# A change to a kernel

A Trainium2 kernel in raw Bass. Each change is traced through the code before it is run; then its result is given, and at the end why.

## The inputs

From the reference program:

~~~python
D_MODEL = 1024
BATCH = 1
SEQ = 1024
DEPTH = 1
PLE_DIM = 256
BLOCK = 128
EPS = 1e-6
ROPE_THETA = 10000.0
RET_HEADS = 4
RET_DK = 128
RET_DV = 128
RET_QKW = RET_HEADS * RET_DK
RET_VW = RET_HEADS * RET_DV
SGU_GROUPS = 4
SGU_GROUP_CH = 128
SGU_WIDTH = SGU_GROUPS * SGU_GROUP_CH
ATT_HEADS = 8
ATT_KV_HEADS = 2
ATT_DH = 64
ATT_GROUP = ATT_HEADS // ATT_KV_HEADS
ATT_QW = ATT_HEADS * ATT_DH
ATT_KVW = ATT_KV_HEADS * ATT_DH
WINDOW = 128
NEG_INF = -1e30
PEER_HEADS = 8
PEER_KEYS = 128
PEER_EXPERTS = PEER_KEYS * PEER_KEYS
PEER_QDIM = 256
PEER_TOPK = 16
IN_WIDTHS = (RET_QKW, RET_QKW, RET_VW, RET_VW,
             SGU_WIDTH, SGU_WIDTH,
             ATT_QW, ATT_KVW, ATT_KVW,
             D_MODEL, D_MODEL, D_MODEL)
D_IN = sum(IN_WIDTHS)
kernel_name = 'hybrid_retention_sgu_swa_peer_encoder'
_drawn_inputs = setup_inputs
def setup_inputs(seed: int = 0) -> dict:
    key = jax.random.key(seed)
    ks = jax.random.split(key, 26)
    nrm = lambda k, shp, sc: jax.random.normal(k, shp, jnp.float32) * sc
    gain = lambda k, shp: 1.0 + 0.05 * jax.random.normal(k, shp, jnp.float32)
    base_decay = jnp.log(2.0 ** (5.0 + jnp.arange(RET_HEADS, dtype=jnp.float32)) - 1.0)
    return {
        'x': nrm(ks[0], (BATCH, SEQ, D_MODEL), 1.0),
        'p': nrm(ks[1], (DEPTH, BATCH, SEQ, PLE_DIM), 1.0),
        'norm_mix': gain(ks[2], (DEPTH, D_MODEL)),
        'w_in': nrm(ks[3], (DEPTH, D_MODEL, D_IN), D_MODEL ** -0.5),
        'ret_decay': base_decay[None, None, :] + nrm(ks[4], (DEPTH, 2, RET_HEADS), 0.1),
        'ret_norm': gain(ks[5], (DEPTH, RET_VW)),
        'sgu_ln_g': gain(ks[6], (DEPTH, SGU_WIDTH)),
        'sgu_ln_b': nrm(ks[7], (DEPTH, SGU_WIDTH), 0.05),
        'sgu_w': nrm(ks[8], (DEPTH, SGU_GROUPS, BLOCK, BLOCK), BLOCK ** -0.5),
        'sgu_b': 1.0 + nrm(ks[9], (DEPTH, SGU_GROUPS, BLOCK), 0.1),
        'att_q_norm': gain(ks[10], (DEPTH, ATT_DH)),
        'att_k_norm': gain(ks[11], (DEPTH, ATT_DH)),
        'att_sink': nrm(ks[12], (DEPTH, ATT_HEADS), 0.5),
        'w_proj_ret': nrm(ks[13], (DEPTH, RET_VW, D_MODEL), RET_VW ** -0.5),
        'w_proj_sgu': nrm(ks[14], (DEPTH, SGU_WIDTH, D_MODEL), SGU_WIDTH ** -0.5),
        'w_proj_att': nrm(ks[15], (DEPTH, ATT_QW, D_MODEL), ATT_QW ** -0.5),
        'w_out': nrm(ks[16], (DEPTH, D_MODEL, D_MODEL), D_MODEL ** -0.5),
        'norm_ffn': gain(ks[17], (DEPTH, D_MODEL)),
        'peer_wq': nrm(ks[18], (DEPTH, D_MODEL, PEER_HEADS * PEER_QDIM), D_MODEL ** -0.5),
        'peer_keys': nrm(ks[19], (DEPTH, PEER_HEADS, 2, PEER_KEYS, PEER_QDIM // 2), (PEER_QDIM // 2) ** -0.5),
        'peer_u': nrm(ks[20], (DEPTH, PEER_EXPERTS, D_MODEL), D_MODEL ** -0.5),
        'peer_v': nrm(ks[21], (DEPTH, PEER_EXPERTS, D_MODEL), PEER_HEADS ** -0.5),
        'norm_ple': gain(ks[22], (DEPTH, D_MODEL)),
        'ple_gate': nrm(ks[23], (DEPTH, D_MODEL, D_MODEL), D_MODEL ** -0.5),
        'ple_proj': nrm(ks[24], (DEPTH, PLE_DIM, D_MODEL), PLE_DIM ** -0.5),
    }
def setup_inputs(seed=0):
    import zlib
    import numpy as np
    out = dict(_drawn_inputs(seed))
    spreads = {}
    factors = {'att_q_norm': 6.827, 'att_k_norm': 6.717, 'att_sink': 8.0, 'norm_ple': 6.931}
    for name, (base, spread) in spreads.items():
        noise = np.random.default_rng([zlib.crc32(name.encode()), seed]).standard_normal(out[name].shape)
        drawn = base * np.exp(spread * noise) if base else spread * noise
        out[name] = __import__('jax').numpy.asarray(drawn.astype(out[name].dtype))
    for name, factor in factors.items():
        out[name] = (out[name] * factor).astype(out[name].dtype)
    return out
~~~

## The kernel

This version passes the check below. Parts that the changes do not touch are left out, as marked.

~~~python
from contextlib import ExitStack
import numpy as np
import concourse.bass as bass
from concourse import mybir
from concourse.alu_op_type import AluOpType as ALU
F32 = mybir.dt.float32
BF16 = mybir.dt.bfloat16
U32 = mybir.dt.uint32
ACT = mybir.ActivationFunctionType
AX = mybir.AxisListType
P = 128
S, D = 1024, 1024
T = S // P
DC = D // P
# ... lines 15 to 19 left out
AH, AKV, AD = 8, 2, 64
AW, AKW = AH * AD, AKV * AD
WIN = 3 * P
NEG = -1e30
PH, PK, PC, TOPK = 8, 128, 128, 16
NSEL = PH * TOPK
CAND = TOPK * TOPK
PLE = 256
HB = 512
# ... lines 29 to 33 left out
class Semaphores:
    def __init__(self):
        self.taken = []
    def new(self, nc, name):
        self.taken.append((name, nc.alloc_semaphore(name)))
        return self.taken[-1][1]
    def prime(self, nc):
        for name, semaphore in self.taken:
# ... lines 42 to 50 left out
        self.eng, self.sem, self.n = eng, sem, 0
# ... lines 52 to 69 left out
def matmuls(pe, out, pairs):
    for n, (lhsT, rhs) in enumerate(pairs):
        last = pe.matmul(out, lhsT, rhs, start=(n == 0), stop=(n == len(pairs) - 1))
    return last
# ... lines 74 to 83 left out
class Decays:
# ... lines 85 to 97 left out
    def loaded(self, eng):
        eng.wait_ge(self.Z["params_in"], 16 * len(self.loads))
# ... lines 100 to 134 left out
def keys_stage(nc, A, R, X):
    NW = 2 * RW + 2 * AKW
    with ExitStack() as ctx:
        sem = lambda n: R["semaphores"].new(nc, "k_" + n)
        sb = lambda n, s: ctx.enter_context(nc.sbuf_tensor("k_" + n, s, F32))
        pb = lambda n, s: ctx.enter_context(nc.psum_tensor("k_" + n, s, F32))
# ... lines 141 to 165 left out
        def _(sp):
            def tile(t, more):
                if more:
                    sp.wait_ge(Z["xs_ready"], t + 1 + FIRST)
                    sp.dma_start(x[:], A["x"][t + 1]).then_inc(x_in, 16)
# ... lines 171 to 176 left out
                sp.dma_start(R["w_branches"][:, t, :], A["w_branches_kept"][t]).then_inc(next_w_in, 16)
                if more:
                    sp.wait_ge(Z["ka_ready"], t + 1 + FIRST)
                    sp.dma_start(tab[:], A["rotary"][t + 1]).then_inc(tab_in, 16)
            sp.dma_start(x[:], A["x"][0]).then_inc(x_in, 16)
            decays.load(sp)
            sp.dma_start(w[:, :, 0:RW], A["w_keys"][:, :, 0:RW]).then_inc(wk_in, 16)
            sp.dma_start(w[:, :, RW:2 * RW], A["w_keys"][:, :, RW:2 * RW]).then_inc(wv_in, 16)
            sp.dma_start(tab[:], A["rotary"][0]).then_inc(tab_in, 16)
            sp.dma_start(w[:, :, 2 * RW:NW], A["w_keys"][:, :, 2 * RW:NW]).then_inc(wa_in, 16)
            sp.dma_start(gain[:], A["att_k_norm"].partition_broadcast(P)).then_inc(gain_in, 16)
# ... lines 188 to 192 left out
        def _(act):
# ... lines 194 to 225 left out
        def _(dve):
# ... lines 227 to 281 left out
        def _(pe):
# ... lines 283 to 288 left out
            def tile(t, more):
# ... lines 290 to 312 left out
                for h in range(RH):
                    hs = slice(h * P, (h + 1) * P)
# ... lines 315 to 318 left out
                for h in range(RH):
                    hs = slice(h * P, (h + 1) * P)
# ... lines 321 to 328 left out
def branches_stage(nc, A, R, X):
    Q_A, Q_R, G_R = (n * HB for n in range(KEPT))
    with ExitStack() as ctx:
        sem = lambda n: R["semaphores"].new(nc, "b_" + n)
        sb = lambda n, s: ctx.enter_context(nc.sbuf_tensor("b_" + n, s, F32))
        pb = lambda n: ctx.enter_context(nc.psum_tensor("b_" + n, [P, HB], F32))
# ... lines 335 to 345 left out
        pt = sb("pt", [P, 2, WIN])
        yt = sb("yt", [P, 2 * RW])
        p0, p1, p2, p3, p4, p5, p6, p7 = (pb(f"p{n}") for n in range(8))
        tab_in, kt_in, v_in, mask_in, yt_out = (sem(n) for n in ("tab_in", "kt_in", "v_in", "mask_in", "yt_out"))
        xnt_in, late_in, gain_in = sem("xnt_in"), sem("late_in"), sem("gain_in")
# ... lines 351 to 355 left out
        Z = {n: sem(n) for n in names}
# ... lines 357 to 363 left out
        def _(sp):
            def load(t):
                sp.wait_ge(Z["gr_done"], t + FIRST)
                sp.dma_start(xnt[:], X["xnt"][t].rearrange("p (c n) -> p c n", c=DC)).then_inc(xnt_in, 16)
                sp.wait_ge(Z["qr_ready"], t + FIRST)
                sp.wait_ge(Z["qa_ready"], t + FIRST)
                sp.dma_start(tab[:], A["rotary"][t]).then_inc(tab_in, 16)
# ... lines 371 to 375 left out
                sp.dma_start(mask[:], A["window_mask"][t]).then_inc(mask_in, 16)
# ... lines 377 to 381 left out
            sp.dma_start(gain[:], A["att_q_norm"].partition_broadcast(P)).then_inc(gain_in, 16)
            sp.dma_start(R["ring"][:], A["w_late"][0:2].rearrange("n p c -> p n c")).then_inc(late_in, 16)
            for i, t in enumerate(GROUPS[0]):
                sp.dma_start(R["xt"][:, i, :], X["xnt"][t]).then_inc(late_in, 16)
# ... lines 386 to 394 left out
        def _(pe):
# ... lines 396 to 429 left out
            def tile(t, before):
# ... lines 431 to 446 left out
                cut(G_R, p2, range(DC // 2, DC)).then_inc(Z["gr_done"], 1)
# ... lines 448 to 462 left out
                for h in range(RH):
                    hs = slice(h * P, (h + 1) * P)
# ... lines 465 to 473 left out
                for out, done, left, right in ((p5, "inner_done", st, lambda hs: v[:, hs]), (p6, "cross_b_done", qt, lambda hs: R["state_b"][:, t + 1, hs]),
# ... lines 475 to 479 left out
                    for h in range(RH):
                        hs = slice(h * P, (h + 1) * P)
# ... lines 482 to 494 left out
        def _(act):
# ... lines 496 to 532 left out
        def _(dve):
# ... lines 534 to 624 left out
GROUPS = ((0, 1), (2, 3, 4), (5, 6, 7))
PAIRS = T * NSEL // 2
HEAD_PAIRS = TOPK // 2
RING = 4
# ... lines 629 to 631 left out
TENSOR_ROWS = 2 * ((1, 3, 5, 7),) + 3 * ((1, 3, 5, 6, 7),) + 3 * ((1, 2, 3, 5, 6, 7),)
ACCS = 3
PLE_TILES = ((0, 1), (2, 3, 4, 5, 6, 7))
PROLOGUE_US = 6.5
def on_tensor(r):
# ... lines 637 to 643 stand in the diff
class Plan:
    def __init__(self):
        self.jobs, self.chunks, self.last_job = [], [], {}
        self.n_y = 0
        self.of = {}
# ... lines 649 to 656 left out
    def add(self, key, kind, us, pa=0, pb=0, chunk=None, n_chunks=0, **at):
        job = Job(kind, us, key, pa, pb, chunk, n_chunks, **at)
        self.jobs.append(job)
        self.of[(kind, *key)] = job
        return job
    def count(self):
        self.jobs.sort(key=lambda job: job.slot)
        self.at = [[] for _ in range(self.n_slots)]
        n_pa = n_pb = 0
        for job in self.jobs:
            job.pa, n_pa = tuple(range(n_pa, n_pa + job.n_pa)), n_pa + job.n_pa
            job.pb, n_pb = tuple(range(n_pb, n_pb + job.n_pb)), n_pb + job.n_pb
# ... lines 669 to 674 stand in the diff
        return first
    def group(self, g):
        tiles = GROUPS[g]
        k = len(tiles)
        for kind, first in (("vs", 0), ("us", 2)):
            c = self.take("w_late", first, first + 1)
            for i in range(k):
                self.add((g, i), kind, 6.9, pa=1, chunk=c, n_chunks=2, g=g, i=i)
        for n in range(UNITS):
            c = self.take("w_late", 4 + 3 * n, 5 + 3 * n)
            for i in range(k):
                self.add((g, n, i), "gate", 6.9, pa=1, chunk=c, n_chunks=2, g=g, n=n, i=i)
# ... lines 687 to 693 left out
            for i in range(k):
                self.add((g, n, i), "proj", 3.5, pb=1, chunk=c, n_chunks=1, g=g, n=n, i=i)
        for i in range(k):
            self.add((g, i), "turn", 1.8, pb=2, g=g, i=i)
        for half in range(2):
            c = self.take("w_late", 22 + 2 * half, 23 + 2 * half)
            for i in range(k):
                self.add((g, half, i), "out", 6.9, pb=1, chunk=c, n_chunks=2, g=g, half=half, i=i)
        for i in range(k):
            self.add((g, i), "xt", 1.8, pb=2, g=g, i=i)
# ... lines 704 to 718 left out
    def earliest(self, job):
        if job.kind == "mix":
            return self.of["vs", job.g, job.i].slot + 4
        if job.kind == "yst":
            return self.of["mix", job.g, job.i].slot + 2
        if job.kind == "vs" and job.g == 1:
            return self.of["query", 0, 4 * len(GROUPS[0]) - 1].slot + 6
        if job.kind == "xt":
            return self.of["out", job.g, 1, job.i].slot + (6 if job.g else 3)
        return 0
    def place(self):
        slot, used = 0, 0.0
        jobs = iter([job for job in self.jobs if job.t is None])
        start = self.of["score", 0, 1]
        for job in jobs:
            if used >= PROLOGUE_US or job.kind == "xt":
# ... lines 735 to 738 left out
            used += job.us
            if job is start:
                break
        self.first = slot + 2
        rest = list(jobs)
        us, at = 0.0, float(self.first)
        of_group = [sum(job.us for job in rest if job.g == g) for g in range(len(GROUPS))]
        rate = [PROLOGUE_US] + [0.0] * (len(GROUPS) - 1)
        begin = self.first + of_group[0] / PROLOGUE_US
        for g in range(1, len(GROUPS)):
            end = self.first + GROUPS[g][0] * NSEL // 2 - 2 * HEAD_PAIRS - 8
            rate[g] = of_group[g] / (end - begin)
            begin = self.first + len(PLE_TILES[0]) * NSEL // 2 + 8
        for job in rest:
# ... lines 753 to 762 stand in the diff
        for t in tiles:
            self.add((t,), "hturn", 1.8, pb=2, t=t)
            for half in range(2):
                self.add((t, half), "pproj", 1.8, pb=1, t=t, half=half)
            for half in range(2):
                self.add((t, half), "pgate", 6.9, pa=1, chunk=c + 2 * half, n_chunks=2, t=t, half=half)
    def place_ple(self):
        free = 0
        for t in range(T):
            queries = [job.slot for job in self.jobs if job.kind == "query" and job.g <= (t not in PLE_TILES[0]) + 1]
            slot = max(self.first + (t + 1) * NSEL // 2, max(queries) + 12, free)
# ... lines 774 to 781 stand in the diff
        ready = lambda q: self.of["scored", self.order[q][0], self.order[q][1] // 2].slot + 1
        def put(slot, q, part):
            assert slot >= ready(q), (slot, q, ready(q))
            self.parts[slot].append((q, part))
            self.part_slot[q, part] = slot
# ... lines 787 to 792 left out
def late_stage(nc, A, R, X):
    plan = Plan()
    with ExitStack() as ctx:
        sem = lambda n: R["semaphores"].new(nc, "l_" + n)
        sb = lambda n, s, d=F32: ctx.enter_context(nc.sbuf_tensor("l_" + n, s, d))
        psum = lambda n, s: ctx.enter_context(nc.psum_tensor("l_" + n, s, F32))
# ... lines 799 to 801 left out
        xt = R["xt"]
        yt = sb("yt", [P, 2 * K * RW])
        merged = sb("merged", [P, K, D])
        ht, o = sb("ht", [P, D]), sb("o", [P, D])
        xn, acc = sb("xn", [P, 2, D]), sb("acc", [P, ACCS, D])
# ... lines 807 to 817 left out
        at = sb("at", [P, 2, TOPK], U32)
# ... lines 819 to 822 left out
        pa = [psum(f"pa{n}", [P, HB]) for n in range(2)]
        pb = [psum(f"pb{n}", [P, HB]) for n in range(4)]
# ... lines 825 to 833 left out
        mt = lambda i: yt[:, i * D:(i + 1) * D]
# ... lines 835 to 837 left out
        chunk = lambda n: R["ring"][:, n % RING, :] if n % RING < 2 else ring_rest[:, n % RING - 2, :]
        wide_chunk = lambda first, c: chunk(first + c // 4).rearrange("p (c n) -> p c n", c=4)[:, c % 4, :]
        number = lambda g, i: sum(len(group) for group in GROUPS[:g]) + i
        last = GROUPS[-1]
        sum_of = lambda t: merged[:, last.index(t), :] if t in last else acc[:, t % ACCS, :]
        xn_of = lambda t: xt[:, last.index(t), :] if t in last else xn[:, t % 2, :]
        turned = lambda g, i: (ht, o, gain)[i][:] if GROUPS[g] is last else xt[:, i, :]
        summed = lambda g, i: merged[:, i, :] if g else acc[:, i, :]
        scaled = lambda g, i: xt[:, i, :] if g else xn[:, i, :]
# ... lines 847 to 849 left out
        ring_in = [sem(f"ring{n}_in") for n in range(RING)]
        xg_in, x_in = ([sem(f"{n}{i}_in") for i in range(K)] for n in ("xg", "x"))
        yt_in = [sem(f"yt{i}_in") for i in range(K)]
        mix_in, ln_in, b_mix_in = sem("mix_in"), sem("ln_in"), sem("b_mix_in")
        bn_step, var_ready, std_ready, vn_ready, ys_ready = (sem(n) for n in ("bn_step", "var_ready", "std_ready", "vn_ready", "ys_ready"))
        h_out, xn_out = [sem(f"h{i}_out") for i in range(K)], [sem(f"xn{i}_out") for i in range(K)]
        keys_in, gain_in = sem("keys_in"), sem("gain_in")
# ... lines 857 to 863 stand in the diff
         searched, best_ready, parts_ready, converted, neg_ready, exp_ready, sum_ready, gate_ready, chosen, at_ready,
         dot_done, act_done, wts_ready, diag_ready, acc_done, acc2_done, h2_ready, h2t_ready) = (sem(n) for n in (
             "merged_done rms_done rms_ready xs_ready prms_done prms_ready prstd_ready out_ready dve_step act_step "
             "searched best_ready parts_ready converted neg_ready exp_ready sum_ready gate_ready chosen at_ready "
             "dot_done act_done wts_ready diag_ready acc_done acc2_done h2_ready h2t_ready").split())
        block = ctx.enter_context(nc.Block())
        def wait(eng, semaphore, n):
            if n > 0:
                eng.wait_ge(semaphore, n)
# ... lines 873 to 876 left out
        def loaded(eng, n):
            wait(eng, ring_in[n % RING], (n // RING + (n % RING >= 2)) * 16)
# ... lines 879 to 882 left out
        def _(sp):
            def load_chunk(n):
                if n >= RING:
                    before = plan.last_job[n - RING]
                    if before.pa:
                        sp.wait_ge(pa_done, before.pa[-1] + 1)
                    else:
                        sp.wait_ge(pb_done, before.pb[-1] + 1)
                source, at = plan.chunks[n]
                sp.dma_start(chunk(n), A[source][at]).then_inc(ring_in[n % RING], 16)
            def load_group(g):
                if g:
                    k = len(GROUPS[g - 1])
                    sp.wait_ge(pa_done, plan.of["query", g - 1, 4 * k - 1].pa[0] + 1)
                    for i, t in enumerate(GROUPS[g]):
                        sp.dma_start(xt[:, i, :], X["xnt"][t]).then_inc(xg_in[i], 16)
                if g:
                    score = plan.of["score", g - 1, 4 * k - 1]
                    sp.wait_ge(pb_done, score.pb[0] + 1)
# ... lines 902 to 904 left out
            def load_branch(g, br):
                if br == 2:
                    sp.wait_ge(pb_done, plan.of["proj", g, 1, len(GROUPS[g]) - 1].pb[0] + 1)
                for i, t in enumerate(GROUPS[g]):
                    sp.dma_start(y_of(br, i), X["yt"][t][:, br // 2 * RW:(br // 2 + 1) * RW]).then_inc(yt_in[i], 16)
            def load_mixing(g):
                if g == 1:
                    sp.wait_ge(pb_done, plan.of["score", 0, 4 * len(GROUPS[0]) - 1].pb[0] + 1)
                if g == 2:
                    sp.wait_ge(pb_done, plan.of["pproj", PLE_TILES[0][-1], 1].pb[0] + 1)
                sp.dma_start(w_mix, A["sgu_w_t"]).then_inc(mix_in, 16)
                sp.dma_start(ln_g, A["sgu_ln_g"].partition_broadcast(P)).then_inc(ln_in, 16)
                sp.dma_start(ln_b, A["sgu_ln_b"].partition_broadcast(P)).then_inc(ln_in, 16)
            def load_x(g):
                for i, t in enumerate(GROUPS[g]):
                    sp.wait_ge(pb_done, plan.of["turn", g, i].pb[-1] + 1)
                    sp.dma_start(merged[:, i, :], A["x"][t]).then_inc(x_in[i], 16)
            def load_keys(g):
                sp.wait_ge(merged_done, sum(len(group) for group in GROUPS[:g + 1]))
                sp.dma_start(keys, A["peer_keys_t"]).then_inc(keys_in, 16)
            def store_normed(g, i):
                sp.wait_ge(xs_ready, sum(len(group) for group in GROUPS[:g]) + i + 1)
                sp.dma_start(X["xn"][GROUPS[g][i]], xt[:, i, :]).then_inc(xn_out[i], 16)
            def load_scores(q):
# ... lines 929 to 931 left out
                wait(sp, searched, q - 1)
                sp.dma_start(s_in[:, q % 2, :, :], X["s"][t][:, h * 2 * PK:(h + 1) * 2 * PK].rearrange("p (a b) -> p a b", a=2)).then_inc(scores_in[q % 2], 16)
            def load_xn(t):
                g = [n for n, group in enumerate(GROUPS) if t in group][0]
                i = GROUPS[g].index(t)
                sp.wait_ge(xn_out[i], (nth(g, i) - (i < K0)) * 16)
                wait(sp, dot_done, (t - 1) * NSEL)
                sp.dma_start(xn[:, t % 2, :], X["xn"][t]).then_inc(xn_in[t % 2], 16)
            def load_h(t):
# ... lines 941 to 947 stand in the diff
                sp.wait_ge(pb_done, score.pb[0] + 1)
                sp.dma_start(wp, A["ple_proj"]).then_inc(wp_in, 16)
            def load_p(t):
                if t > 1:
                    sp.wait_ge(pb_done, plan.of["pproj", t - 2, 1].pb[0] + 1)
                sp.dma_start(p_t[:, t % 2, :, :], A["p_t"][t]).then_inc(pt_in[t % 2], 16)
# ... lines 954 to 960 stand in the diff
            sp.dma_start(b_mix[:], A["sgu_b_col"]).then_inc(b_mix_in, 16)
            load_group(0)
            sp.dma_start(gain[:], A["norm_ffn"].partition_broadcast(P)).then_inc(gain_in, 16)
            chunks_at, scores_at, normed_at = ([[] for _ in range(plan.n_slots)] for _ in range(3))
            for g, group in enumerate(GROUPS):
                for i in range(len(group) if 0 < g < len(GROUPS) - 1 else 0):
                    normed_at[plan.of["out", g, 1, i].slot + 3].append((g, i))
            for n in range(RING, len(plan.chunks)):
                chunks_at[plan.last_job[n - RING].slot].append(n)
            for q, (t, h) in enumerate(plan.order):
                scores_at[max(plan.part_slot[q - 2, 2] if q > 1 else 0, plan.of["scored", t, h // 2].slot)].append(q)
            for s in range(plan.n_slots):
# ... lines 973 to 986 left out
                for t in range(K0, last[0]):
# ... lines 988 to 991 left out
                    given = plan.of["pgate", t - ACCS, 1].slot + 4 if t >= ACCS else 0
# ... lines 993 to 996 left out
                for t in range(T):
                    if s == plan.of["hturn", t].slot - 3:
                        load_p(t)
                    for half in range(2):
                        if s == plan.of["pgate", t, half].slot + 2:
                            store_half(t, half)
# ... lines 1003 to 1009 stand in the diff
                c, n = divmod(r, TOPK)
                if n == 0:
                    pool.wait_ge(chosen, c + 1)
                    pool.tensor_copy(at[:, c % 2, :], expert[:, c % 3, :]).then_inc(at_ready, 1)
                    pool.wait_ge(at_ready, c + 1)
# ... lines 1015 to 1019 left out
                pool.indirect_dma_start(out=rows[:, r % SLOTS, :], out_offset=None, in_=A["peer_uv"],
                                        in_offset=bass.IndirectOffsetOnAxis(ap=at[:, c % 2, n:n + 1], axis=0)).then_inc(row_in[r % SLOTS], 16)
# ... lines 1022 to 1026 left out
        def _(pe):
            def into_pa(n):
                wait(pe, pa_free[n % 2], n // 2)
                return pa[n % 2]
            def into_pb(n):
                wait(pe, pb_free[n % 4], n // 4)
                return pb[n % 4]
            def turn8(job, x_c):
                for half in range(2):
                    out = into_pb(job.pb[half])
# ... lines 1037 to 1049 stand in the diff
                out = into_pb(job.pb[0])
                for n in range(G):
                    gs = slice(n * GC, (n + 1) * GC)
                    last = pe.matmul(out[:, gs], w_mix[:, n, :], vg(job.i)[:, gs], start=True, stop=True)
                last.then_inc(pb_done, 1)
            def turn_gated(job):
                pe.wait_ge(ys_ready, number(job.g, job.i) + 1)
                out = into_pb(job.pb[0])
                for c in range(4):
                    last = pe.transpose(out[:, c * P:(c + 1) * P], ug(job.i)[:, c * P:(c + 1) * P], R["ident"][:])
                last.then_inc(pb_done, 1)
            def proj(job):
                if job.i == 0:
                    loaded(pe, job.chunk)
                br = job.n // 2
                if br == 1:
                    freed_pb(pe, plan.of["yst", job.g, job.i].pb[0])
                else:
                    pe.wait_ge(yt_in[job.i], (nth(job.g, job.i) * 2 - (br == 0)) * 16)
                matmuls(pe, into_pb(job.pb[0])[:], [(y_of(br, job.i)[:, c * P:(c + 1) * P], wide_chunk(job.chunk, c)) for c in range(4)]).then_inc(pb_done, 1)
# ... lines 1070 to 1093 stand in the diff
                for c in range(4):
                    last = pe.transpose(o[:, c * P:(c + 1) * P], q_of(job.y)[:, c * P:(c + 1) * P], R["ident"][:])
                last.then_inc(pb_done, 1)
            def score(job):
                pe.wait_ge(keys_in, 16 * (job.g + 1))
                freed_pb(pe, qturn_of[job.y].pb[0])
                o = into_pb(job.pb[0])
                for c in range(4):
                    last = pe.matmul(o[:, c * P:(c + 1) * P], qt_of(job.y)[:, c * P:(c + 1) * P], keys[:, job.j * 4 + c, :], start=True, stop=True)
                last.then_inc(pb_done, 1)
            def turn_sum(job):
                pe.wait_ge(h2_ready, job.t + 1)
                turn8(job, lambda c: sum_of(job.t)[:, c * P:(c + 1) * P])
            def project(job):
                n = [n for n, tiles in enumerate(PLE_TILES) if job.t in tiles][0]
                pe.wait_ge(wp_in, (n + 1) * 16)
# ... lines 1110 to 1121 stand in the diff
                if first:
                    wait(pe, h2_ready, r // NSEL)
                for half in range(2):
                    hs = slice(half * HB, (half + 1) * HB)
                    ins = pe.matmul(acc2[:, hs], diag[n_pe(r) % DIAGS][:], rows[:, r % SLOTS, D + half * HB:D + (half + 1) * HB], start=first, stop=last)
# ... lines 1127 to 1132 stand in the diff
                g = pair_of(s - 1)
                if g is not None:
# ... lines 1135 to 1142 stand in the diff
            def gelu_gated(job):
                act.wait_ge(pa_done, job.pa[0] + 1)
                wait(act, h_out[job.i], (nth(job.g, job.i) - 1 - (job.i < K0)) * 16)
                act.activation(vg(job.i) if job.kind == "vs" else ug(job.i), pa[job.pa[0] % 2][:], ACT.Gelu).then_inc(pa_free[job.pa[0] % 2], 1)
            def deviation(g, i):
                act.wait_ge(var_ready, number(g, i) + 1)
                act.activation(mv[:, i, 2:3], mv[:, i, 1:2], ACT.Sqrt, scale=1.0, bias=R["eps"][:]).then_inc(std_ready, 1)
            def keep_gated(job):
                n = job.pb[0]
                act.wait_ge(pb_done, n + 1)
# ... lines 1153 to 1157 left out
            def sigmoid_gate(job):
                act.wait_ge(pa_done, job.pa[0] + 1)
                if job.n == 0 and job.i:
                    act.wait_ge(vn_ready, number(job.g, len(GROUPS[job.g]) - 1) + 1)
                if job.g == 2 and job.n == 0:
                    act.wait_ge(pb_done, plan.of["pproj", PLE_TILES[0][-1], 1].pb[0] + 1)
                if job.n:
                    freed_pb(act, plan.of["proj", job.g, job.n - 1, job.i].pb[0])
                act.activation(sg(job.i), pa[job.pa[0] % 2][:], ACT.Sigmoid).then_inc(pa_free[job.pa[0] % 2], 1)
            def keep_merged(job):
                for half in range(2):
                    n = job.pb[half]
                    act.wait_ge(pb_done, n + 1)
                    act.copy(mt(job.i)[:, half * HB:(half + 1) * HB], pb[n % 4][:]).then_inc(pb_free[n % 4], 1)
            def norm(g, i):
                k = sum(len(group) for group in GROUPS[:g]) + i
                freed_pb(act, plan.of["out", g, 1, i].pb[0])
                wait(act, rms_ready, k)
# ... lines 1176 to 1179 left out
                wait(act, xs_ready, k)
                act.activation(rms[:, 1:2], rms[:, 0:1], ACT.Sqrt, scale=1.0 / D, bias=R["eps"][:]).then_inc(rms_ready, 1)
            def keep_normed(job):
                g, i = job.g, job.i
                if GROUPS[g] is not last:
                    wait(act, xn_out[i], (nth(g, i) - (i < K0)) * 16)
                for half in range(2):
                    n = job.pb[half]
                    act.wait_ge(pb_done, n + 1)
                    if half == 0:
                        act.wait_ge(pb_done, job.pb[1] + 1)
                    act.copy(turned(g, i)[:, half * HB:(half + 1) * HB], pb[n % 4][:]).then_inc(pb_free[n % 4], 1)
            def keep_query(job):
                n = job.pa[0]
                act.wait_ge(pa_done, n + 1)
                if job.y > 1:
                    act.wait_ge(pb_done, qturn_of[job.y - 2].pb[0] + 1)
                act.copy(q_of(job.y), pa[n % 2][:]).then_inc(pa_free[n % 2], 1)
            def keep_turned(job):
                n = job.pb[0]
                act.wait_ge(pb_done, n + 1)
                act.copy(qt_of(job.y), pb[n % 4][:]).then_inc(pb_free[n % 4], 1)
            def keep_scores(job):
                n, y = job.pb[0], job.y
                act.wait_ge(pb_done, n + 1)
                wait(act, s_out[y % 2], y // 2 * 16)
# ... lines 1206 to 1208 left out
            def norm_sum(job):
                t = job.t
                act.wait_ge(h2_ready, t + 1)
                wait(act, out_ready, 2 * t)
                wait(act, prms_ready, t)
                act.activation(o[:], sum_of(t), ACT.Square, accum_out=prms[:, 0:1]).then_inc(prms_done, 1)
                act.wait_ge(prms_done, t + 1)
                wait(act, prstd_ready, t)
                act.activation(prms[:, 1:2], prms[:, 0:1], ACT.Sqrt, scale=1.0 / D, bias=R["eps"][:]).then_inc(prms_ready, 1)
            def keep_sum(job):
                for half in range(2):
                    n = job.pb[half]
                    act.wait_ge(pb_done, n + 1)
# ... lines 1222 to 1226 left out
            def sigmoid_sum(job):
                n = job.pa[0]
                act.wait_ge(prstd_ready, job.t + 1)
                act.wait_ge(pa_done, n + 1)
                wait(act, out_ready, 2 * (job.t - 1) + job.half + 1)
                act.activation(o[:, job.half * HB:(job.half + 1) * HB], pa[n % 2][:], ACT.Sigmoid, scale=prms[:, 2:3]).then_inc(pa_free[n % 2], 1)
# ... lines 1233 to 1247 left out
            def weights(g):
# ... lines 1249 to 1253 left out
                for r in (2 * g, 2 * g + 1) if on_tensor(2 * g) else (2 * g + 1, 2 * g):
                    m = r % TOPK
                    ins = act.mul(wts[:, m:m + 1], dots[:, m:m + 1], gates[:, c % 3, m:m + 1])
                    if on_tensor(r):
                        order(ins)
                        wait(act, acc2_done, n_pe(r) - DIAGS + 1)
# ... lines 1260 to 1263 left out
            programs = {"vs": gelu_gated, "us": gelu_gated, "yst": keep_gated, "gate": sigmoid_gate, "turn": keep_merged, "xt": keep_normed, "query": keep_query, "qturn": keep_turned, "score": keep_scores,
# ... lines 1265 to 1291 left out
        def _(dve):
# ... lines 1293 to 1315 left out
            def gated(job):
                n, i = job.pb[0], job.i
                by_group = lambda ap: ap.rearrange("p (g n) -> p g n", g=G)
                dve.wait_ge(pb_done, n + 1)
# ... lines 1320 to 1324 left out
            def merge(job):
# ... lines 1326 to 1329 left out
                dve.wait_ge(pb_done, n + 1)
                if br == 0:
                    wait(dve, h_out[job.i], (nth(job.g, job.i) - 1 - (job.i < K0)) * 16)
# ... lines 1333 to 1341 left out
            def add_input(job):
                n = job.pb[0]
                dve.wait_ge(pb_done, n + 1)
                dve.wait_ge(x_in[job.i], nth(job.g, job.i) * 16)
                hs = slice(job.half * HB, (job.half + 1) * HB)
# ... lines 1347 to 1360 left out
            def output(t, half):
                hs, n = slice(half * HB, (half + 1) * HB), plan.of["pproj", t, half].pb[0]
                freed_pa(dve, plan.of["pgate", t, half].pa[0])
                dve.wait_ge(pb_done, n + 1)
                evacuate(n, tt(o[:, hs], o[:, hs], pb[n % 4][:], ALU.mult))
                tt(sum_of(t)[:, hs], sum_of(t)[:, hs], o[:, hs], ALU.add).then_inc(out_ready, 1)
# ... lines 1367 to 1374 left out
            def search_keys(q, half):
                dve.wait_ge(scores_in[q % 2], (q // 2 + 1) * 16)
                wait(dve, converted, q)
                top16(s_in[:, q % 2, half, :], top[:, half, :], top_at[:, half, :])
            def search_pairs(q):
                tt(grid(cand[:]), top[:, 0, :].unsqueeze(2).to_broadcast(square), top[:, 1, :].unsqueeze(1).to_broadcast(square), ALU.add).then_inc(searched, 1)
                dve.wait_ge(searched, q + 1)
                wait(dve, gate_ready, q - 1)
# ... lines 1383 to 1387 left out
            def choose(q):
                dve.wait_ge(converted, q + 1)
                wait(dve, at_ready, q - 2)
# ... lines 1391 to 1407 left out
            def weigh(r):
                t, n = r // NSEL, r % TOPK
                dve.wait_ge(wts_ready, n_dve(r) + 1)
                wait(dve, acc_done, n_dve(r))
                if r % NSEL == 0 and K0 <= t < last[0]:
                    dve.wait_ge(acc_in[t % ACCS], (t // ACCS + (t % ACCS >= K0)) * 16)
                dve.scalar_tensor_tensor(out=sum_of(t), in0=rows[:, r % SLOTS, D:2 * D], scalar=wts[:, n:n + 1], in1=sum_of(t),
                                         op0=ALU.mult, op1=ALU.add).then_inc(acc_done, 1)
            def finish(t):
                dve.wait_ge(acc_done, n_dve((t + 1) * NSEL))
                dve.wait_ge(acc2_done, n_pe((t + 1) * NSEL))
                tt(sum_of(t), sum_of(t), acc2[:], ALU.add).then_inc(h2_ready, 1)
                dve.wait_ge(h2_ready, t + 1)
            programs = {"vs": variance, "mix": gated, "proj": merge, "out": add_input, "hturn": reciprocal_rms}
# ... lines 1422 to 1456 left out
def build_program(nc, A, X=None):
    if X is None:
        X = {n: nc.dram_tensor(f"kept_{n}", s, F32).ap() for n, s in SPILLS.items()}
    with ExitStack() as ctx:
# ... lines 1461 to 1463 left out
        R["ring"] = ctx.enter_context(nc.sbuf_tensor("all_ring", [P, 2, CHUNK], F32))
        R["xt"] = ctx.enter_context(nc.sbuf_tensor("all_xt", [P, max(len(group) for group in GROUPS), D], F32))
# ... lines 1466 to 1494 left out
def layout(x, p, norm_mix, w_in, ret_decay, ret_norm, sgu_ln_g, sgu_ln_b, sgu_w, sgu_b, att_q_norm, att_k_norm, att_sink, w_proj_ret, w_proj_sgu,
# ... lines 1496 to 1502 left out
    heads = [n // 2 + (AH // AKV) * (n % 2) for n in range(AH)]
# ... lines 1504 to 1511 left out
        br, half = divmod(n, 2)
# ... lines 1513 to 1534 left out
def kernel(**inputs):
# ... lines 1536 to 1539 left out
    A = {n: nc.dram_tensor(f"in_{n}", a.shape, mybir.dt.from_np(a.dtype), kind="ExternalInput").ap() for n, a in arrays.items()}
    A["out"] = nc.dram_tensor("out", (T, P, D), F32, kind="ExternalOutput").ap()
# ... lines 1542 to 1544 left out
~~~

## The check

Each version is built for the chip and then run in the instruction-level simulator with its race detector on. The run must end, and the outputs must be finite and agree with the reference within bounds. A version can fail by a data race, a semaphore race, a deadlock, NaN or inf, wrong values, a read of memory that it has not written, or a refusal by the build. The simulator fills memory that was never written with NaN and refuses most reads of bytes that still belong to an earlier tile.

## Change 1, to the kernel above

~~~diff
--- before.py
+++ after.py
@@ -637,7 +637,7 @@
     return r % 8 in TENSOR_ROWS[r // NSEL]
 class Job:
     def __init__(self, kind, us, at, n_pa, n_pb, chunk, n_chunks, g=None, i=None, n=None, half=None, j=None, y=None, t=None):
-        self.kind, self.us, self.at, self.slot = kind, us, at, None
+        self.kind, self.us, self.at, self.slot, self.head = kind, us, at, None, None
         self.n_pa, self.n_pb, self.chunk, self.n_chunks = n_pa, n_pb, chunk, n_chunks
         self.pa, self.pb = (), ()
         self.g, self.i, self.n, self.half, self.j, self.y, self.t = g, i, n, half, j, y, t
@@ -669,6 +669,13 @@
             for k in range(job.n_chunks):
                 self.last_job[job.chunk + k] = job
             self.at[job.slot].append(job)
+        self.tails, self.heads = ([[] for _ in range(self.n_slots)] for _ in range(2))
+        for job in self.jobs:
+            if job.head is not None and job.head < job.slot:
+                self.tails[job.slot].append(job)
+                self.heads[job.head].append((job, True))
+            else:
+                self.heads[job.slot].append((job, False))
     def take(self, source, *indices):
         first = len(self.chunks)
         self.chunks += [(source, n) for n in indices]
@@ -753,10 +760,16 @@
             if job.g == 2:
                 at = max(at, float(begin))
             at = max(at, float(self.earliest(job)))
-            job.slot = int(at)
-            at += job.us / rate[job.g]
+            if job.n_chunks == 2:
+                job.head = int(at)
+                at += job.us / 2 / rate[job.g]
+                job.slot = int(at)
+                at += job.us / 2 / rate[job.g]
+            else:
+                job.slot = int(at)
+                at += job.us / rate[job.g]
         self.end = self.first + PAIRS
-        self.n_slots = self.end + 10
+        self.n_slots = self.end + 12
         self.place_ple()
     def ple(self, tiles):
         c = self.take("w_late", 34, 35, 36, 37)
@@ -774,8 +787,9 @@
             self.of["hturn", t].slot = slot + 1
             for half in range(2):
                 self.of["pproj", t, half].slot = slot + 2
-                self.of["pgate", t, half].slot = slot + 3 + half
-            free = slot + 6
+                self.of["pgate", t, half].head = slot + 3 + 2 * half
+                self.of["pgate", t, half].slot = slot + 4 + 2 * half
+            free = slot + 8
     def searches(self):
         self.order = [(t, h) for t in range(T) for h in range(PH)]
         self.parts, self.part_slot = [[] for _ in range(self.n_slots)], {}
@@ -857,7 +871,7 @@
         s_out, scores_in = [sem(f"s{n}_out") for n in range(2)], [sem(f"scores{n}_in") for n in range(2)]
         xn_in, acc_in = [sem(f"xn{n}_in") for n in range(2)], [sem(f"acc{n}_in") for n in range(ACCS)]
         row_in = [sem(f"row{n}_in") for n in range(SLOTS)]
-        wp_in, pt_in, out_done = sem("wp_in"), [sem(f"pt{n}_in") for n in range(2)], sem("out_done")
+        wp_in, pt_in, out_done = sem("wp_in"), [sem(f"pt{n}_in") for n in range(2)], [sem(f"out{n}_done") for n in range(ACCS)]
         pa_done, pb_done = sem("pa_done"), sem("pb_done")
         pa_free, pb_free = [sem(f"pa{n}_free") for n in range(2)], [sem(f"pb{n}_free") for n in range(4)]
         (merged_done, rms_done, rms_ready, xs_ready, prms_done, prms_ready, prstd_ready, out_ready, dve_step, act_step,
@@ -941,7 +955,7 @@
                 g = [n for n, group in enumerate(GROUPS) if t in group][0]
                 i = GROUPS[g].index(t)
                 sp.wait_ge(h_out[i], (nth(g, i) - (i < K0)) * 16)
-                wait(sp, out_done, (t - ACCS + 1) * 32)
+                wait(sp, out_done[t % ACCS], t // ACCS * 32)
                 sp.dma_start(acc[:, t % ACCS, :], X["h"][t]).then_inc(acc_in[t % ACCS], 16)
             def load_wp(n):
                 score = plan.of["score", n + 1, 4 * len(GROUPS[n + 1]) - 1]
@@ -954,7 +968,7 @@
             def store_half(t, half):
                 hs = slice(half * HB, (half + 1) * HB)
                 sp.wait_ge(out_ready, 2 * t + half + 1)
-                sp.dma_start(A["out"][t][:, hs], sum_of(t)[:, hs]).then_inc(out_done, 16)
+                sp.dma_start(A["out"][t][:, hs], sum_of(t)[:, hs]).then_inc(out_done[t % ACCS], 16)
             for n in range(2, RING):
                 load_chunk(n)
             load_mixing(0)
@@ -1003,7 +1017,8 @@
                 for n in range(len(PLE_TILES)):
                     if s == plan.of["score", n + 1, 4 * len(GROUPS[n + 1]) - 1].slot + 1:
                         load_wp(n)
-            sp.wait_ge(out_done, T * 32)
+            for n in range(ACCS):
+                sp.wait_ge(out_done[n], len(range(n, T, ACCS)) * 32)
         @block.gpsimd
         def _(pool):
             def row(r):
@@ -1037,13 +1052,27 @@
                     for c in range(4):
                         last = pe.transpose(out[:, c * P:(c + 1) * P], x_c(half * 4 + c), R["ident"][:])
                     last.then_inc(pb_done, 1)
-            def gate(job):
-                if job.i == 0:
+            def head(job, out, x, whole):
+                if job.i in (0, None):
                     loaded(pe, job.chunk)
+                for c in range(4):
+                    pe.matmul(out, x[:, c * P:(c + 1) * P], wide_chunk(job.chunk, c), start=(c == 0), stop=False)
+                if whole:
+                    return tail(job, out, x)
+            def tail(job, out, x):
+                if job.i in (0, None):
                     loaded(pe, job.chunk + 1)
+                for c in range(4, DC):
+                    last = pe.matmul(out, x[:, c * P:(c + 1) * P], wide_chunk(job.chunk, c), start=False, stop=(c == DC - 1))
+                return last
+            def gate(job, whole):
                 if job.kind == "vs":
                     wait(pe, xg_in[job.i], (nth(job.g, job.i) - (job.i < len(GROUPS[0]))) * 16)
-                matmuls(pe, into_pa(job.pa[0])[:], [(xt[:, job.i, c * P:(c + 1) * P], wide_chunk(job.chunk, c)) for c in range(DC)]).then_inc(pa_done, 1)
+                last = head(job, into_pa(job.pa[0])[:], xt[:, job.i, :], whole)
+                if whole:
+                    last.then_inc(pa_done, 1)
+            def gate_rest(job):
+                tail(job, pa[job.pa[0] % 2][:], xt[:, job.i, :]).then_inc(pa_done, 1)
             def mix(job):
                 pe.wait_ge(mix_in, (job.g + 1) * 16)
                 pe.wait_ge(vn_ready, number(job.g, job.i) + 1)
@@ -1070,24 +1099,25 @@
             def turn(job):
                 pe.wait_ge(merged_done, sum(len(group) for group in GROUPS[:job.g]) + job.i + 1)
                 turn8(job, lambda c: merged[:, job.i, c * P:(c + 1) * P])
-            def out(job):
-                if job.i == 0:
-                    loaded(pe, job.chunk)
-                    loaded(pe, job.chunk + 1)
+            def out(job, whole):
                 for n in plan.of["turn", job.g, job.i].pb:
                     freed_pb(pe, n)
-                matmuls(pe, into_pb(job.pb[0])[:], [(mt(job.i)[:, c * P:(c + 1) * P], wide_chunk(job.chunk, c)) for c in range(DC)]).then_inc(pb_done, 1)
+                last = head(job, into_pb(job.pb[0])[:], mt(job.i), whole)
+                if whole:
+                    last.then_inc(pb_done, 1)
+            def out_rest(job):
+                tail(job, pb[job.pb[0] % 4][:], mt(job.i)).then_inc(pb_done, 1)
             def turn_normed(job):
                 pe.wait_ge(xs_ready, sum(len(group) for group in GROUPS[:job.g]) + job.i + 1)
                 turn8(job, lambda c: scaled(job.g, job.i)[:, c * P:(c + 1) * P])
-            def query(job):
-                if job.i == 0:
-                    loaded(pe, job.chunk)
-                    loaded(pe, job.chunk + 1)
+            def query(job, whole):
                 for n in plan.of["xt", job.g, job.i].pb:
                     freed_pb(pe, n)
-                x = turned(job.g, job.i)
-                matmuls(pe, into_pa(job.pa[0])[:], [(x[:, c * P:(c + 1) * P], wide_chunk(job.chunk, c)) for c in range(DC)]).then_inc(pa_done, 1)
+                last = head(job, into_pa(job.pa[0])[:], turned(job.g, job.i), whole)
+                if whole:
+                    last.then_inc(pa_done, 1)
+            def query_rest(job):
+                tail(job, pa[job.pa[0] % 2][:], turned(job.g, job.i)).then_inc(pa_done, 1)
             def turn_query(job):
                 freed_pa(pe, query_of[job.y].pa[0])
                 o = into_pb(job.pb[0])
@@ -1110,12 +1140,12 @@
                 pe.wait_ge(pt_in[job.t % 2], (job.t // 2 + 1) * 16)
                 hs = slice(job.half * HB, (job.half + 1) * HB)
                 matmuls(pe, into_pb(job.pb[0])[:], [(p_t[:, job.t % 2, k, :], wp[:, k, hs]) for k in range(2)]).then_inc(pb_done, 1)
-            def gate_product(job):
-                loaded(pe, job.chunk)
-                loaded(pe, job.chunk + 1)
+            def gate_product(job, whole):
                 for n in plan.of["hturn", job.t].pb:
                     freed_pb(pe, n)
-                matmuls(pe, into_pa(job.pa[0])[:], [(ht[:, c * P:(c + 1) * P], wide_chunk(job.chunk, c)) for c in range(DC)]).then_inc(pa_done, 1)
+                head(job, into_pa(job.pa[0])[:], ht, whole)
+            def gate_product_rest(job):
+                tail(job, pa[job.pa[0] % 2][:], ht).then_inc(pa_done, 1)
             def weigh(r):
                 first, last = n_pe(r) == n_pe(r // NSEL * NSEL), n_pe(r) + 1 == n_pe((r // NSEL + 1) * NSEL)
                 pe.wait_ge(diag_ready, n_pe(r) + 1)
@@ -1127,6 +1157,7 @@
                 ins.then_inc(acc2_done, 1)
             query_of = {job.y: job for job in plan.jobs if job.kind == "query"}
             qturn_of = {job.y: job for job in plan.jobs if job.kind == "qturn"}
+            rests = {"vs": gate_rest, "us": gate_rest, "gate": gate_rest, "out": out_rest, "query": query_rest, "pgate": gate_product_rest}
             programs = {"vs": gate, "us": gate, "mix": mix, "yst": turn_gated, "gate": gate, "proj": proj, "turn": turn, "out": out, "xt": turn_normed, "query": query, "qturn": turn_query, "score": score,
                         "hturn": turn_sum, "pproj": project, "pgate": gate_product}
             for s in range(plan.n_slots):
@@ -1135,8 +1166,13 @@
                     for r in (2 * g, 2 * g + 1):
                         if on_tensor(r):
                             weigh(r)
-                for job in plan.at[s]:
-                    programs[job.kind](job)
+                for job in plan.tails[s]:
+                    rests[job.kind](job)
+                for job, partly in plan.heads[s]:
+                    if job.n_chunks == 2:
+                        programs[job.kind](job, not partly)
+                    else:
+                        programs[job.kind](job)
         @block.scalar
         def _(act):
             order = Order(act, act_step)
~~~

### Trace

1. The diff, in order.
- `Job` gains `head`, initially None.
- `count` builds `tails` and `heads` per slot.
- `place` gives two-chunk jobs a `head` and a later `slot`; `n_slots` becomes `end + 12`.
- `place_ple` spreads `pgate` over slots +3 to +6, and `free` becomes +8.
- `out_done` becomes three semaphores indexed by `t % ACCS`; `load_h`, `store_half` and the final wait use them.
- On TensorE, `gate`, `out`, `query` and `gate_product` split into four matmuls for chunk `c` and four for `c+1`. They touch banks `pa`/`pb`, `ring_in`, `pa_done` and `pb_done`.
- The PE loop issues tails, then heads.

2. Accumulation arithmetic. `head` issues c=0..3 with `start=(c == 0)`, `stop=False`; `tail` issues c=4..7 with `start=False`, stop at c=7. `wide_chunk(first, c)` selects `chunk(first + c // 4)`, so the head reads only `job.chunk` and the tail only `job.chunk + 1`. The eight products and their order match the old `range(DC)`. Does anything clear the bits of an open bank? The Trainium skill's PSUM page says a `first_mm` matmul clears the whole bank on its quadrants, so another group starting in that bank would break the sum. The `weigh` matmuls go to `acc2`, outside `pa` and `pb`. The open question is the numbering of `pa` and `pb`.

3. Bank numbering. `count` numbers banks by `slot`, the tail slot, while heads allocate at `head`. Within a group, `place` advances `at` by half, sets `slot`, then advances by half again. Sample at rate 2.6: at=136.0 gives head 136, slot int(137.33)=137, next head int(138.65)=138. When one tail and the next head share a slot, tails run first. So group jobs never nest, and completion increments follow numbering. If both halves fall in one slot, `job.head < job.slot` is false and the job runs whole; a later job in that slot comes after it in the stable order. Order holds within groups.

4. Could a split `out` deadlock on `into_pb`? An `out` numbered n waits for n-4 to be freed. If four `pb` uses were issued between its head and tail, n-4 would come later in PE order. The only non-group `pb` users are `hturn` (two) and `pproj` (one each, two halves). This needs a PLE tile inside the `out` span of a group, so the slot ranges decide.

5. PLE against groups. For tiles 0 and 1 the slot is at least the last query of groups 0 and 1 plus 12, and `first + (t+1)*64`. Call that query's offset q. Tile 0 sits at max(64, q+12), tile 1 at max(128, q+20). Group 2 starts no earlier than offset 2*64+8=136. Tiles 2 to 7 wait for group 2's last query plus 12. Thus PLE follows each group's queries; only tile 1 can meet the start of group 2. Group 2's `out` jobs come long after its six gate units, so step 4's suspicion closes.

6. Tile 1 against `vs` of group 2. If q is at most 108, tile 1 is at 128: half 0 has head 131, tail 132; half 1 has head 133, tail 134, below 136. For larger q, half 0's tail is q+24 and half 1's is q+26. The PLE chunks fill all four ring places; if group 2's chunks follow them, `load_chunk` for the first needs half 0's tail. A `vs` head at 136 before that tail would hang, requiring q above 112. Is q that large? Nominal group 1 end is 2*64-16-8=104. With printed costs plus about 1.8 for unseen ones, group 1 totals roughly 418 µs, rate about 4.4. `vs` waiting for query+6 adds about 4 slots; `xt` waiting for `out`+6 adds about 4. End is near 112, and the last query precedes trailing turns and scores, so q is near 109 and q+24 near 133. The gap is small, and some costs and orders are left out, but the estimate clears it.

7. Two open `pa` groups near that border. Suppose `pgate` half 1 and `vs` overlap. Adjacent numbers map to different `pa` banks, and `tails` follows the sorted order, so `pa_done` still counts correctly. At rate near 2.6 a half takes about 1.3 slots, so `vs` is always split and no whole job ties with a PLE tail. That closes this order suspicion.

8. Chunk lifetime. `last_job` records the job for both chunks, and `load_chunk` waits for its completion number, incremented only by the tail's last matmul. The head's chunk therefore stays until the tail. `loaded` is called for `job.i in (0, None)`: i=0 for groups, None for `pgate`. For i>0 the earlier i=0 head and tail have already waited on the same queue. The semaphore cannot advance again before the last user.

9. Operand lifetime. `gate_rest` reads `xt[:, job.i, :]`; `load_group` replaces `xt` after the last query's `pa_done`. `out_rest` reads `mt`, and norming waits for `out` to be freed. `query_rest` reads the same `turned` view as its head. For `pgate`, `ht` is read to +6 and the next `hturn` is at least +9; the exact wait in `keep_sum` is left open. The visible completion count is still the full product, so consumers of it cannot observe a half sum.

10. Return values. `gate`, `out` and `query` take `last` from `tail` when whole. `gate_product` drops it, but `pgate` has head +3+2h and slot +4+2h, always partly, so its increment always comes from the rest. Prologue jobs have `head` None, enter `heads` as False, and run whole.

11. Output semaphores. Loads in `range(K0, last[0])` cover t=2,3,4. t=2 needs `out_done[2]` at 0, no wait; t=3 needs `out_done[0]` at 32; t=4 needs `out_done[1]` at 32. Those are both halves of tiles 0 and 1, the earlier holders of these `acc` places. Final counts are 3, 3 and 2 tiles: 96, 96 and 64. Each wait is a full total, as the Trainium skill's DMA page requires, since an intermediate count does not show which bytes landed.

12. Last slots. Tile 7 is at `end` unless pushed; half 1's tail is `end+6`, its store at `end+8`, below `end+12`. Tiles 2 onward, eight apart from about offset 308, catch up by offset 384, so nothing pushes tile 7.

13. Weighing. No certain fault appears. The riskiest new access is the deferred tail into an open bank; tails-before-heads plus tail-slot numbering closes it. The remaining risk is the narrow slot distance in step 6, a hang if it were wrong. A pass is forecast.

Verdict before the run: it passes the check (chance of passing: 79 in 100).

### Result

The version passed the check. It also gave the right result on a Trainium2 chip.

## Why change 1 passed

A near version failed with a semaphore race:

~~~text
SemaphoreRace: SP (I-2106) waits for semaphore $152 l_out_done >= 32, which can be met by SP (I-2086) (incremented it to 32) and also by SP (I-2103) (incremented it to 48): on hardware the wait may pass after either.
~~~

From that version to this one:

~~~diff
--- before.py
+++ after.py
@@ -872,5 +872,5 @@
         xn_in, acc_in = [sem(f"xn{n}_in") for n in range(2)], [sem(f"acc{n}_in") for n in range(ACCS)]
         row_in = [sem(f"row{n}_in") for n in range(SLOTS)]
-        wp_in, pt_in, out_done = sem("wp_in"), [sem(f"pt{n}_in") for n in range(2)], sem("out_done")
+        wp_in, pt_in, out_done = sem("wp_in"), [sem(f"pt{n}_in") for n in range(2)], [sem(f"out{n}_done") for n in range(ACCS)]
         pa_done, pb_done = sem("pa_done"), sem("pb_done")
         pa_free, pb_free = [sem(f"pa{n}_free") for n in range(2)], [sem(f"pb{n}_free") for n in range(4)]
@@ -956,5 +956,5 @@
                 i = GROUPS[g].index(t)
                 sp.wait_ge(h_out[i], (nth(g, i) - (i < K0)) * 16)
-                wait(sp, out_done, (t - ACCS + 1) * 32)
+                wait(sp, out_done[t % ACCS], t // ACCS * 32)
                 sp.dma_start(acc[:, t % ACCS, :], X["h"][t]).then_inc(acc_in[t % ACCS], 16)
             def load_wp(n):
@@ -969,5 +969,5 @@
                 hs = slice(half * HB, (half + 1) * HB)
                 sp.wait_ge(out_ready, 2 * t + half + 1)
-                sp.dma_start(A["out"][t][:, hs], sum_of(t)[:, hs]).then_inc(out_done, 16)
+                sp.dma_start(A["out"][t][:, hs], sum_of(t)[:, hs]).then_inc(out_done[t % ACCS], 16)
             for n in range(2, RING):
                 load_chunk(n)
@@ -1018,5 +1018,6 @@
                     if s == plan.of["score", n + 1, 4 * len(GROUPS[n + 1]) - 1].slot + 1:
                         load_wp(n)
-            sp.wait_ge(out_done, T * 32)
+            for n in range(ACCS):
+                sp.wait_ge(out_done[n], len(range(n, T, ACCS)) * 32)
         @block.gpsimd
         def _(pool):
~~~

The pass depends on counting output stores per `acc` place. In the near version every store raised one `out_done` and `load_h` waited for `(t - ACCS + 1) * 32`. The message's `>= 32` fits t = 3. Its increments to 32 and 48 are likely tile 0's second half and tile 1's first half, so a third store could be issued before the wait. The rule behind it is that a store's increment which the wait did not count must be ordered after the wait or after the increments that it counted. The DMA page gives the mechanism: a store's increment of 16 arrives from engines that finish independently, so two stores in flight can fill one count before tile 0 has been read out.

Here `out_done[t % ACCS]` separates them. For t = 3 the wait is `out_done[0]` at 32, which only tile 0's two stores can reach. Tile 3's stores follow `out_ready`, which depends on `acc_in` from this load.

The old kernel had the same counter. Why it passed is left open here; most of the lines placing `load_h` are left out.

The split sums hold: head and tail use different chunks, only c = 0 starts the bank, and `pa_done` or `pb_done` rises after the tail.

The trace in hindsight. The forecast was right. Step 11 decided the place where the near version broke: its waits of 0, 32 and 32 and totals of 96, 96 and 64 recount correctly. It did not say that one shared counter lets tile 1's store meet tile 3's wait, nor that tile 3's own increments come after its load. Step 6 rested on left-out costs and chunk order for its q near 109 against the limit of 112; the pass settles that doubt about a hang. Step 9 left the wait in `keep_sum` open, and the pass found no fault there. Step 12's offset of about 308 was an estimate.

To carry over. When a change moves DMA stores to other slots, check for each wait on their semaphore whether a later store can be issued before it without being ordered after the stores that it counts. If so, a counter per buffer place, whose next increment depends on that wait, keeps the count unambiguous.
